# A change to a kernel

A Trainium2 kernel in raw Bass. Each change is traced through the code before it is run; then its result is given, and at the end why.

## The inputs

From the reference program:

~~~python
D_MODEL = 1024
BATCH = 1
SEQ = 512
DEPTH = 2
GRID_W = 64
CTX_LEN = 256
N_EVEN = (DEPTH + 1) // 2
N_ODD = DEPTH // 2
EPS = 1e-6
ML_HEADS = 4
ML_DK = 64
ML_DV = 128
ML_CHUNK = 64
SC_WIDTH = D_MODEL // 2
CONV_K = 3
HYB_SIZES = (ML_HEADS * ML_DK, ML_HEADS * ML_DK, ML_HEADS * ML_DV, ML_HEADS * ML_DV, 4 * ML_HEADS, SC_WIDTH, SC_WIDTH, SC_WIDTH)
HYB_IN = sum(HYB_SIZES)
HYB_OUT = ML_HEADS * ML_DV + SC_WIDTH
ATT_HEADS = 16
KV_HEADS = 4
HEAD_DIM = 64
ATT_IN = (ATT_HEADS + 2 * KV_HEADS) * HEAD_DIM
Q_BLOCK = 128
ROPE_THETA = 10000.0
MLP_HIDDEN = 4 * D_MODEL
DEPTH_2 = 1
CHUNK = 64
N_MEM = 256
SB_HEADS = 8
SB_HEAD_DIM = 64
SB_WIDTH = SB_HEADS * SB_HEAD_DIM
SB_BLOCK = 128
CONV_CH = 256
CONV_WIDTH = 31
SSM_CH = 256
SSM_GROUP = 16
SSM_GROUPS = SSM_CH // SSM_GROUP
SSM_STATE = 64
MIX_WIDTH = SB_WIDTH + CONV_CH + SSM_CH
IN_PROJ = 3 * SB_WIDTH + 2 * CONV_CH + SSM_CH
XA_HEADS = 4
XA_HEAD_DIM = D_MODEL // XA_HEADS
XA_WIDTH = XA_HEADS * XA_HEAD_DIM
def setup_inputs(seed=0):
    out = dict(first_inputs(seed))
    for name, value in second_inputs(seed + 1).items():
        if name != "x":
            out[name + "_2"] = value
    return out
def setup_inputs(seed=0):
    import zlib
    import numpy as np
    out = dict(_drawn_inputs(seed))
    spreads = {}
    factors = {'mlstm_norm_g': 6.261,
     'q_norm_g': 8.0,
     'k_norm_g': 8.0,
     'norm_mix_g_2': 6.666,
     'sb_q_norm_g_2': 8.0,
     'sb_k_norm_g_2': 8.0,
     'conv_dw_b_2': 7.826,
     'conv_ln_g_2': 8.0,
     'conv_ln_b_2': 8.0,
     'ssm_lam_re_2': 8.0,
     'ssm_lam_im_2': 3.111,
     'ssm_log_dt_2': 4.075,
     'ssm_b_re_2': 4.426,
     'ssm_b_im_2': 4.128,
     'ssm_c_re_2': 4.698,
     'ssm_c_im_2': 4.089,
     'branch_norm_g_2': 7.237,
     'norm_xa_g_2': 8.0,
     'norm_mem_g_2': 8.0,
     'xa_q_norm_g_2': 8.0,
     'xa_k_norm_g_2': 8.0,
     'norm_ffn_g_2': 8.0}
    for name, (base, spread) in spreads.items():
        noise = np.random.default_rng([zlib.crc32(name.encode()), seed]).standard_normal(out[name].shape)
        drawn = base * np.exp(spread * noise) if base else spread * noise
        out[name] = __import__('jax').numpy.asarray(drawn.astype(out[name].dtype))
    for name, factor in factors.items():
        out[name] = (out[name] * factor).astype(out[name].dtype)
    return out
~~~

## The kernel

This version passes the check below. Parts that the changes do not touch are left out, as marked.

~~~python
from contextlib import ExitStack
import numpy as np
import concourse.bass as bass
from concourse import mybir
F32 = mybir.dt.float32
F32R = mybir.dt.float32r
ALU = mybir.AluOpType
ACT = mybir.ActivationFunctionType
AX = mybir.AxisListType
P = 128
D = 1024
KC = D // P
# ... lines 13 to 15 left out
EPS = 1e-6
REG = {"c": (0, NCTX), "x": (NCTX, NT)}
# ... lines 18 to 21 left out
ATT_HEADS, KV_HEADS, HEAD_DIM = 16, 4, 64
# ... lines 23 to 39 left out
def column_numbers(spec):
# ... lines 41 to 44 left out
    numbers["total"] = at
    return numbers
PC = column_numbers([("ada_b", 96), ("n1g", 16), ("n2g", 16), ("conv_w", 12), ("mn_g", 4), ("gate_b", 4),
# ... lines 48 to 77 left out
def block_program(nc, wstream, adastream, xin, mem, cvec, pcols, consts, ropes, ssm_b, ssm_c, small, out):
    stack = ExitStack()
    with stack:
        sems = {}
        def S(name):
            if name not in sems:
                sems[name] = stack.enter_context(nc.semaphore(name))
            return sems[name]
# ... lines 86 to 106 left out
        PCT = sb("PCT", [P, PC["total"]])
# ... lines 108 to 133 left out
        PS = nc.alloc_psum_tensor("PS", [P, 8, 512], F32)
# ... lines 135 to 204 left out
        RN = tiny("RN", [P, 2, ML_HEADS])
        HS = sb("HS", [P, 6, ML_HEADS, ML_DV], offset=hb_at)
        DT = sb("DT", [P, 2, ML_HEADS, P], offset=hb_at + 12288)
        QW = sb("QW", [P, 2, 2, P], offset=hb_at + 16384)
        KW = sb("KW", [P, 2, ML_HEADS, 64], offset=hb_at + 18432)
        STATE = [sb("STATE0", [P, 2, 2 * (ML_DV + 1)], offset=hb_at + 20480),
                 sb("STATE1", [P, 2, 2 * (ML_DV + 1)], offset=arena + 67840)]
        JUNK = sb("JUNK", [P, ML_HEADS, P], offset=arena + 12288)
        SEL = [sb("SEL0", [100, ML_HEADS, 64], F32R, offset=rows_at + 1536),
               sb("SEL1", [100, ML_HEADS, 64], F32R, offset=hb_at + 22560)]
        CS = sb("CS", [P, 2, NX], offset=ada_at)
        QH = sb("QH", [P, KC, NX], F32R, offset=arena)
        QL = sb("QL", [P, KC, NX], F32R, offset=arena + 16384)
        QA = sb("QA", [P, KC, NX], offset=arena + 16384)
        KHL = sb("KHL", [P, KV_HEADS, NT], F32R, offset=arena + 32768)
        KH = sb("KH", [P, 2, NT], F32R, offset=arena + 63488)
        KL = sb("KL", [P, 2, NT], F32R, offset=cb_at)
        KA = sb("KA", [P, 2, NT], offset=cb_at)
        VH = sb("VH", [P, 6, KV_HEADS, P], F32R, offset=arena + 45056)
        VL = sb("VL", [P, 6, 256], F32R, offset=arena + 57344)
        VA = sb("VA", [P, 6, 256], offset=arena + 57344)
        R2 = sb("R2", [P, 2, NX], offset=ada_at + 4096)
        HT = sb("HT", [P, NX], offset=arena + 69632)
        def hsq(j, n):
            return X[:, 2 * (j % 2):2 * (j % 2) + n // NCTX, 0:NCTX]
        def hr(j, n):
            return X[:, 4 + 2 * (j % 2):4 + 2 * (j % 2) + n // NCTX, 0:NCTX]
        def spans(x):
            return x.rearrange("p (a n) -> p a n", n=NCTX)
        XR = sb("XR", [P, KC, NT], F32R, offset=base)
        HTL = sb("HTL", [P, NX], offset=ada_at + 6144)
        PH2 = sb("PH2", [P, 2, NT], F32R, offset=hb_at + 12288)
        PL2 = sb("PL2", [P, 2, NT], F32R, offset=hb_at + 18432)
        PA2 = sb("PA2", [P, 2, NT], offset=hb_at + 18432)
        PROBS = [(XR[:, 2 * i:2 * i + 2, 0:256], XR[:, 4 + 2 * i:6 + 2 * i, 0:256], X[:, 4 + 2 * i:6 + 2 * i, 0:256])
                 for i in range(2)]
        PROBS += [(PH2[:, :, 0:256], PL2[:, :, 0:256], PA2[:, :, 0:256])]
        QB = sb("QB", [P, 3, NX], F32R, offset=arena + 63488)
        QC = sb("QC", [P, 3, NX], F32R, offset=cb_at)
        RC = sb("RC", [P, NX], offset=cb_at + 6144)
        RD = sb("RD", [64, NX], offset=arena + 69632)
        SM = sb("SM", [P, ATT_HEADS * 4], F32R, offset=arena + 71680)
        IDR = sb("IDR", [P, P], F32R, offset=arena + 71936)
        def key_row(kv, kb):
            s = 3 * kv + kb // 2
            return H(s // 2)[:, s % 2, kb % 2 * P:(kb % 2 + 1) * P]
        def kv_of(n):
            return 2 * (n // 8) + n % 2
        def halves(x):
            return x.rearrange("p (a b) -> p a b", a=2)
        HJOBS = [(1 + c, r, KA[:, c, REG[r][0]:REG[r][1]], PC["kg"], r == "x") for c in range(2) for r in "xc"]
        HJOBS += [(3 + c, "x", QA[:, c, :], PC["qg"], True) for c in range(8)]
        HSPLIT = [(KH[:, c, REG[r][0]:REG[r][1]], KL[:, c, REG[r][0]:REG[r][1]]) for c in range(2) for r in "xc"]
# ... lines 258 to 263 stand in the diff
        SMALL = sb("SMALL", [P, 1536], offset=ada_at)
        PRM = sb("PRM", [P, 24, KC], offset=prm_at)
        KM = sb("KM", [P, KC, NCTX], offset=arena)
        VM = sb("VM", [P, 2, D], offset=arena + 8192)
        QS = sb("QS", [P, 4, NX], offset=arena + 16384)
        KS = sb("KS", [P, 4, NX], offset=arena + 24576)
        VS = sb("VS", [P, 4, NX], offset=arena + 32768)
        UU = sb("UU", [P, 2, NX], offset=arena + 40960)
        CY = sb("CY", [P, 2, NX], offset=arena + 45056)
        SQM = sb("SQM", [P, 2, NX], offset=arena + 24576)
        TB = sb("TB", [P, 4, NX], offset=arena + 28672)
        NTM = sb("NTM", [P, 3, NX], offset=arena + 53504)
        GT = sb("GT", [P, 2, NX], offset=arena + 36864)
        GR = sb("GR", [P, 2, NX], offset=arena + 67584)
        CH = sb("CH", [P, 2, NX + 32], offset=arena + 49152)
        YS = sb("YS", [P, 2, NX], offset=arena + 45056)
        SQ2 = sb("SQ2", [P, 2, NX], offset=arena + 53504)
        HR2 = sb("HR2", [P, 2, NX], offset=arena + 57600)
        HT2 = sb("HT2", [P, 2, NX], offset=arena + 61696)
        AB = sb("AB", [P, 2, 1280], offset=arena + 53504)
        SPB = sb("SPB", [P, 1280], offset=arena + 63744)
        TC = sb("TC", [P, KC, P], offset=cb_at)
        TS_ = sb("TS_", [P, KC, P], offset=cb_at + 4096)
        BT = sb("BT", [P, 2, KC, P], offset=ha_at + 8192)
        CC = sb("CC", [P, 2, KC, P], offset=ha_at + 16384)
        BX = sb("BX", [P, 2, 4, P], offset=arena + 68864)
        PX = sb("PX", [P, 2, KC, 64], offset=arena + 67840)
        DTM = sb("DTM", [P, 2, NX], offset=ha_at + 24576)
        IN = sb("IN", [P, 2, 2, NX], offset=ha_at + 28672)
        ZZ = sb("ZZ", [P, 2, NX], offset=ha_at + 38912)
        XX = sb("XX", [P, 2, NX], offset=ha_at + 43008)
        RSG = sb("RSG", [P, 3, NX], offset=arena + 61440)
        XQ = sb("XQ", [P, KC, NX], offset=arena + 16384)
        SQ3 = sb("SQ3", [P, 2, NX], offset=arena + 32768)
        HR3 = sb("HR3", [P, 2, NX], offset=arena + 36864)
        HT3 = sb("HT3", [P, 2, NX], offset=arena + 40960)
        XP = sb("XP", [P, 2, NCTX], offset=arena + 45056)
        XT = sb("XT", [P, 2, 2, NX], offset=arena + 49152)
        VB = sb("VB", [P, 2, NT], offset=arena + 61440)
        (R_DT, R_MAG, R_TH, R_COS, R_SIN, R_FR, R_FI, R_W0C, R_W7N, R_W7C, R_W7S, R_T0, R_T1, R_T2, R_T3, R_AR,
         R_AI) = range(17)
        def prm(i, c=None):
            return PRM[:, i, :] if c is None else PRM[:, i, c:c + 1]
        MIX_ORDER = [4, 5, 0, 1, 2, 3, 6, 7]
        MIX_GROUP = [0, 0, 1, 1, 1, 1, 2, 2]
        MIX_FIRST = [1, 0, 1, 0, 0, 0, 1, 0]
        MIX_LAST = [0, 1, 0, 0, 0, 1, 0, 1]
        MIX_FIRST, MIX_LAST = [bool(x) for x in MIX_FIRST], [bool(x) for x in MIX_LAST]
        MIX_DIM = [256, 512, 256]
        MIX_BANK = [4, 5, 7]
        GATE_BANK, VALUE_BANK = [7, 2], [0, 6]
        def mix_source(k):
            return CH[:, k, 0:NX] if k < 2 else QS[:, k - 2, :] if k < 6 else UU[:, k - 6, :]
        class Head:
            def __init__(self, name, jobs, sq, hr, ht):
                self.name, self.jobs, self.sq, self.hr, self.ht = name, jobs, sq, hr, ht
                self.first_square = [sum(len(j[1]) for j in jobs[:i]) for i in range(len(jobs) + 1)]
        jobs2 = [(i, [((QS if i < 4 else KS)[:, i % 4, :], PC["qs8"] if i < 4 else PC["sbkg"])], NX, C_BLK, HEAD_DIM)
# ... lines 322 to 349 left out
        def _(sp):
# ... lines 351 to 385 left out
            load(CS[:, :, :], ropes, "ropes_in")
# ... lines 387 to 435 left out
        def _(pool):
            def low(t, q=0):
                pool.wait_ge(S("w_hi"), q * 4 + t + 1)
                for half in (slice(0, TILE // 2), slice(TILE // 2, TILE)):
                    a = pool.tensor_tensor(HL[:, t % RING, 1, half], RAW[:, t % RAW_RING, half],
                                           HL[:, t % RING, 0, half].bitcast(F32), ALU.subtract)
# ... lines 442 to 461 left out
            for j, i in enumerate(CONV_ORDER):
                pool.wait_ge(S("conv_hi"), j + 1)
                pool.tensor_tensor(HB[:, i, 1, :], CO[:, i, :], HB[:, i, 0, :].bitcast(F32),
                                   ALU.subtract).then_inc(S("conv_lo"), 1)
            lows(25 + AHEAD, T_OUT1 + AHEAD)
            def head_low(j):
# ... lines 468 to 470 left out
                pool.tensor_tensor(lo, HJOBS[j][2], hi.bitcast(F32), ALU.subtract).then_inc(S("hn_low"), 1)
            head_low(6)
            for g in range(6 * ATT_HEADS):
# ... lines 474 to 477 left out
                pool.tensor_tensor(rest, full, high.bitcast(F32), ALU.subtract).then_inc(S("att_prob"), 1)
            lows(T_OUT1 + AHEAD, T_TURNS)
            linked = [0]
            def link(ins):
                linked[0] += 1
                ins.then_inc(S("pool_link"), 1)
                pool.wait_ge(S("pool_link"), linked[0])
# ... lines 485 to 494 left out
            def turn_sums(wide):
                c1, s1 = TC[:, :, wide:2 * wide], TS_[:, :, wide:2 * wide]
                tt(c1, c1, PX[:, 0, :, 0:wide], ALU.subtract)
# ... lines 498 to 501 left out
                tt(prm(R_W7C), prm(R_T0), prm(R_T1), ALU.subtract)
# ... lines 503 to 518 left out
        def _(pe):
# ... lines 520 to 619 left out
            def keep_clock(n, bk=4):
                for _ in range(n):
                    pe.matmul(PS[:, bk, 0:NCTX], const(C_ONE), CST[:, 0:2, :].rearrange("p n m -> p (n m)"), start=True, stop=True)
            def norm_sum(n, regions, squares=None):
# ... lines 624 to 629 left out
                if n != "0a":
                    keep_clock(2 if len(blocks) > 4 else 1)
# ... lines 632 to 636 left out
            def norm_spread(n, regions):
                if n != "0a":
                    keep_clock(2)
# ... lines 640 to 645 left out
                if n != "0a":
                    keep_clock(6 if n in ("0b", "1a") else 4)
# ... lines 648 to 780 left out
                if i == 8:
                    norm_spread("0a", "cx")
            for g in range(3):
                ada_columns(g)
            ready = norm_ready("0a")
            t = 0
            gemm_pair(t, "cx", H, ready=ready)
            for i in range(2, 5):
                gemm(t + i, "cx", H)
            t += 5
            gemm_banks(t, 4, (2, 3, 0, 1, 4, 5), (2, 3, 0, 1, 5, 6))
            t += 4
            for i in range(16):
                gemm(t, "cx", H)
                t += 1
                if i == 2:
                    key_turns()
                if i == 4:
                    row_turns()
            turn = mlstm()
            ready = None
            def mix0_ready(k):
                if k == 4 + CONV_ORDER[1]:
                    turn(4)
                if k == 0:
                    turn(5)
                if k < 4:
                    pe.wait_ge(S("mix0_lo"), 6)
                else:
                    pe.wait_ge(S("conv_lo"), CONV_ORDER.index(k - 4) + 1)
            gemm_pair(t, "cx", H, ready=mix0_ready, order=[4 + i for i in CONV_ORDER[:2]] + [0, 1, 2, 3] + [4 + i for i in CONV_ORDER[2:]])
            for j in range(2, 8):
                gemm(t + j, "cx", H)
            t += 8
            mlp(0, t, "cx")
            t += 64
            norm_sum("1a", "cx")
            norm_spread("1a", "cx")
            gemm_wide(t, 2, 256, range(6), (0, 1, 2, 3, 4, 7), ready=norm_ready("1a"))
            t += 2
            def head_sum(j):
                lo, hi = REG[HJOBS[j][1]]
                pe.wait_ge(S("hn_square"), j + 1)
                if j == 0:
                    pe.wait_ge(S("free_V"), freed_by["V"][t])
                if j >= 2:
                    pe.wait_ge(S("hn_scaled"), j - 1)
                pe.matmul(spans(PS[:, 5 + 2 * (j % 2), 0:hi - lo]), const(C_BLK), hsq(j, hi - lo),
                          start=True, stop=True).then_inc(S("hn_sum"), 1)
            for i in range(1, SLOTS + 1):
                if i < SLOTS:
                    gemm(t, ["c", "x"] if i < 3 else "x", H)
                    t += 1
# ... lines 834 to 840 stand in the diff
            pe.wait_ge(S("act_once"), ACT_ONCE["att_fixed"])
            def rows_read(v):
                if v >= 0 and v % 5 == 4:
                    pe.wait_ge(S("att_shift"), v // 5 + 1)
                elif v >= 0:
                    pe.wait_ge(S("att_max"), 4 * (v // 5) + v % 5 + 1)
            def att_rows(n, b):
                v = 5 * n + b
                if b == 0:
                    pe.wait_ge(S(f"q_in{n % 3}"), 48 * (n // 3 + 1))
                rows_read(v - 2)
                for bk, lo, hi in ((0, 0, 512), (1, 512, NT)):
                    mm = pe.matmul(PS[:, 2 * (v % 2) + bk, 0:hi - lo], QB[:, n % 3, b * P:(b + 1) * P],
                                   KHL[:, kv_of(n), lo:hi], start=True, stop=True)
                mm.then_inc(S("att_rows"), 1)
            def att_turn(n):
                pe.wait_ge(S("att_max"), 4 * n + 4)
                for b in range(4):
                    mm = pe.matmul(PS[0:1, 2 * (n % 2), b * P:(b + 1) * P], SM[:, 4 * n + b:4 * n + b + 1],
                                   IDR[:, :], start=True, stop=True)
                mm.then_inc(S("att_turn"), 1)
            def att_scores(n, kb):
                g, kv = 6 * n + kb, kv_of(n)
                if g >= 2:
                    pe.wait_ge(S("att_exp"), g - 1)
                dst = PS[:, 4 + g % 2, :]
                pe.matmul(dst, KHL[:, kv, kb * P:(kb + 1) * P], QB[:, n % 3, :], start=True, stop=False)
                if kb == 0:
                    pe.wait_ge(S("att_shift"), n + 1)
                pe.matmul(dst, key_row(kv, kb), QC[:, n % 3, :], start=False, stop=True).then_inc(S("att_scores"), 1)
            def att_values(g):
                n, kb = g // 6, g % 6
                kv = kv_of(n)
                high, rest, _ = PROBS[g % 3]
                if kb == 0 and n >= 2:
                    pe.wait_ge(S("att_out"), n - 1)
                dst = halves(PS[:, 6 + n % 2, :])
                pe.wait_ge(S("att_ph"), g + 1)
                pe.matmul(dst, VH[:, kb, kv, :], high, start=(kb == 0), stop=False)
                pe.matmul(halves(PS[0:64, 6 + n % 2, :]), VL[:, kb, 64 * kv:64 * kv + 64], high,
                          start=False, stop=(kb == 5), skip_group_check=True)
                pe.wait_ge(S("att_prob"), g + 1)
                pe.matmul(dst, VH[:, kb, kv, :], rest, start=False, stop=(kb == 5)).then_inc(S("att_values"), 1)
            for b in range(4):
                att_rows(0, b)
            att_turn(0)
            for b in range(2):
                att_rows(1, b)
            for g in range(6 * ATT_HEADS):
                n, kb = g // 6, g % 6
                att_scores(n, kb)
                if g >= 3:
                    att_values(g - 3)
# ... lines 894 to 1126 left out
        def _(act):
            def high(t, q=0):
# ... lines 1129 to 1133 left out
                act.activation(HL[:, t % RING, 0, :], RAW[:, t % RAW_RING, :], ACT.Copy).then_inc(S("w_hi"), 1)
# ... lines 1135 to 1137 left out
            def evac(t, regions, dst, func=ACT.Copy, scale=1.0, sem="free_A"):
# ... lines 1139 to 1147 left out
            def rsqrt(parts, n, sem):
                for r, total in parts:
                    a = act.activation(r, total, ACT.Ln, scale=1.0 / n, bias=EPSC[:, 0:1])
# ... lines 1151 to 1158 left out
            def norm_high(n, k, regions, bias):
                act.wait_ge(S("norm_scaled"), of_norm(n, "scaled", k + 1))
                for r in regions:
# ... lines 1162 to 1164 left out
                    a = act.activation(H(k)[:, 0, lo:hi], norm_buffer(k)[:, lo:hi], ACT.Identity if bias else ACT.Copy, **f)
# ... lines 1166 to 1209 left out
            act.activation(CB[:, :, :], PS[:, 0:4, :].rearrange("p (v b) n -> p v (b n)", v=2),
                           ACT.Copy).then_inc(S("c_rows_read"), 1)
            norm_root("0a", "cx")
            for g in range(3):
# ... lines 1214 to 1216 left out
                act.activation(ROW[:, g * ADA_ROWS * P:(g + 1) * ADA_ROWS * P], PS[0:2, ROW_BANK[g], :],
                               ACT.Copy).then_inc(S("act_once"), 1)
# ... lines 1219 to 1229 left out
            for i in range(4):
# ... lines 1231 to 1240 left out
                if i == 2:
                    act.wait_ge(S("gate_rows"), 2)
                    act.activation(A8[0:36, :], RA[:, :], ACT.Copy).then_inc(S("row_hi"), 1)
                if i == 3:
                    act.wait_ge(S("dve_once"), ONCE["v_ones"])
                    for j, (b, bk) in enumerate(((2, 2), (3, 3), (0, 0), (1, 1), (4, 5), (5, 6))):
# ... lines 1247 to 1250 left out
                        a = act.activation(V1[:, b, :, 0:ML_DV], by_head(PS[:, bk, :]), ACT.Copy)
                    a.then_inc(S("free_V"), 4)
            for i in range(4):
# ... lines 1254 to 1259 left out
                if i == 0:
# ... lines 1261 to 1263 left out
                    for j in range(3):
                        a = act.activation(KTOK[:, 2 * j:2 * j + 2, :, :].rearrange("p b h n -> p (b h n)"), PS[:, 4 + j, :], ACT.Copy)
                    a.then_inc(S("act_once"), 1)
                if i == 1:
# ... lines 1268 to 1271 left out
                    act.activation(RHO[:, :, :, :], PS[:, 7, 96:120].rearrange("p (d c b) -> p d c b", d=2, c=2),
                                   ACT.Copy).then_inc(S("act_once"), 1)
                    act.wait_ge(S("gate_rows"), 4)
                    act.activation(M8[0:36, :], RM[:, :], ACT.Copy).then_inc(S("row_hi"), 1)
                    act.activation(RA[:, :], RA[:, :], ACT.Exp).then_inc(S("act_once"), 1)
                if i == 2:
                    act.wait_ge(S("gate_rows"), 5)
                    act.wait_ge(S("act_once"), ACT_ONCE["row_exp"])
                    act.activation(E8[0:36, :], RA[:, :], ACT.Copy).then_inc(S("row_hi"), 1)
                if i == 3:
                    act.wait_ge(S("gate_rows"), 6)
                    act.activation(NIDR[:, :], const(C_ID), ACT.Copy, scale=-1.0)
                    act.activation(SEL[0][:, :, :], T8[0:100, 0, :].unsqueeze(2).to_broadcast([100, ML_HEADS, 64]), ACT.Copy)
                    for d in range(2):
                        a = act.activation(MASKR[:, d, :], const(C_MF if d == 0 else C_MB), ACT.Copy)
# ... lines 1287 to 1296 left out
            def first_half(n):
                d, b = ML_STEPS[n]
                act.wait_ge(S("inverse"), n + 1)
                for h in range(ML_HEADS):
                    a = act.activation(HS[:, b, h, :], numerators()[:, h // 2, h % 2, 0:ML_DV], ACT.Copy,
# ... lines 1302 to 1315 left out
                act.wait_ge(S("h_rsqrt"), 2 * i + 1)
                act.activation(RT[:, i % 2, :], RT[:, i % 2, :], ACT.Exp, scale=-0.5).then_inc(S("h_rsqrt"), 1)
            def high_h(i):
                b = ML_STEPS[DONE[i]][1]
                act.wait_ge(S("h_out"), i + 1)
                act.activation(HA[:, :, 0, tok(b)], HS[:, b, :, :], ACT.Copy).then_inc(S("h_hi"), 1)
            def high_conv(i):
                act.activation(HB[:, i, 0, :], CO[:, i, :], ACT.Copy).then_inc(S("conv_hi"), 1)
            act.wait_ge(S("tile_done"), 25)
            for s in range(N_ML + 3):
                if s < N_ML:
                    decays(s)
                if s == 0:
                    act.activation(SEL[1][:, :, :], T8[0:100, 1, :].unsqueeze(2).to_broadcast([100, ML_HEADS, 64]),
                                   ACT.Copy).then_inc(S("act_once"), 1)
                if 1 <= s <= N_ML and not SECOND[s - 1]:
                    first_half(s - 1)
                if s == N_ML:
                    act.wait_ge(S("summed"), N_ML)
                    act.wait_ge(S("state_new"), states_until(N_ML))
                    for i in CONV_ORDER[:2]:
                        high_conv(i)
                if s - 1 in DONE:
                    squares(DONE.index(s - 1))
                if s - 3 in DONE:
                    high_h(DONE.index(s - 3))
            act.wait_ge(S("mix0_lo"), 6)
            for i in CONV_ORDER[2:]:
                high_conv(i)
            t = 25
            for i in range(8):
                tile(t)
                square("0b", i, 0, NT, "x_new", of_norm("0a", "x_new", i + 1))
                t += 1
            norm_root("0b", "cx")
            norm("0b", "cx", shift((0, 3)))
            mlp(0, t, "cx", "1a")
            t += 64
            norm_root("1a", "cx")
            norm("1a", "cx", shift((1, 0)))
            tile(t)
            tile(t + 1)
            t += 2
            def head_rsqrt(j):
                lo, hi = REG[HJOBS[j][1]]
                act.wait_ge(S("hn_sum"), j + 1)
                if j >= 2:
                    act.wait_ge(S("hn_scaled"), j - 1)
                r = hr(j, hi - lo)
                rsqrt([(r, spans(PS[:, 5 + 2 * (j % 2), 0:hi - lo]))], HEAD_DIM, "hn_rsqrt")
                act.wait_ge(S("hn_rsqrt"), 3 * j + 1)
                act.activation(r, r, ACT.Exp, scale=-0.5).then_inc(S("hn_rsqrt"), 1)
                act.wait_ge(S("hn_rsqrt"), 3 * j + 2)
# ... lines 1369 to 1374 stand in the diff
                               ACT.Copy).then_inc(S("act_once"), 1)
            def fixed_keys(k):
                act.activation(H(k)[64:P, :, 0:256], const(C_ID)[64:P, 64:65].unsqueeze(1).to_broadcast([64, 2, 256]), ACT.Copy)
            def fixed_queries():
                act.activation(IDR[:, :], const(C_ID), ACT.Copy)
                act.wait_ge(S("k_in"), 16 * 5 * KV_HEADS)
                act.activation(QC[64:P, :, :], const(C_ID)[64:P, 0:1].unsqueeze(1).to_broadcast([64, 3, NX]),
                               ACT.Copy).then_inc(S("act_once"), 1)
            def head_high(j):
                act.wait_ge(S("hn_ready"), j + 1)
                act.activation(HSPLIT[j][0], HJOBS[j][2], ACT.Copy).then_inc(S("hn_high"), 1)
            for i in range(1, SLOTS + 2):
                if i < SLOTS:
                    tile(t)
                    for j, (slot, r, dst, g, _) in enumerate(HJOBS):
                        if slot != i:
                            continue
                        src = bank(t % 2, r)
                        if j >= 2:
                            act.wait_ge(S("hn_sum"), j - 1)
                        act.activation(dst, src, ACT.Copy, scale=pc(g))
                        a = act.activation(hsq(j, dst.shape[-1]), spans(src), ACT.Square)
                        a.then_inc(S("hn_square"), 1)
                    act.wait_ge(S("hn_square"), sum(x[0] <= i for x in HJOBS))
                    act.sem_inc(S("free_A"), 1)
                    t += 1
                for j, job in enumerate(HJOBS):
                    if job[0] == i - 1:
                        head_rsqrt(j)
                if i == 1:
                    values_high()
                if 4 <= i < 10:
                    fixed_keys(i - 4)
                for j, job in enumerate(HJOBS[:-1]):
                    if job[0] == i - 3:
                        head_high(j)
                if i == SLOTS:
                    fixed_queries()
            def att_exp(g):
                high, _, full = PROBS[g % 3]
                act.wait_ge(S("att_scores"), g + 1)
                if g >= 3:
                    act.wait_ge(S("att_values"), g - 2)
                act.activation(full, halves(PS[:, 4 + g % 2, :]), ACT.Exp, scale=HEAD_DIM ** -0.5).then_inc(S("att_exp"), 1)
                act.wait_ge(S("att_exp"), g + 1)
                act.activation(high, full, ACT.Copy).then_inc(S("att_ph"), 1)
            def att_high(c):
                act.wait_ge(S("att_out"), 2 * c + 2)
                act.activation(H(c)[:, 0, NCTX:NT], RC[:, :], ACT.Copy).then_inc(S("att_high"), 1)
            for g in range(6 * ATT_HEADS):
                att_exp(g)
                n = g // 6
                if g % 6 == 3 and n == LATE_HIGH:
                    head_high(len(HJOBS) - 1)
# ... lines 1429 to 1441 left out
            def head_evac(hd, t, s, reg="x"):
# ... lines 1443 to 1449 left out
                act.activation(dst, bank(t % 2, reg), ACT.Copy, scale=pc(g))
# ... lines 1451 to 1453 left out
            def heads_rsqrt(hd, j):
# ... lines 1455 to 1458 left out
                rsqrt([(hd.hr[:, j % 2, 0:n], PS[:, 5 + 2 * (j % 2), 0:n])], dim, hd.name + "_rsqrt")
                act.wait_ge(S(hd.name + "_rsqrt"), (3 if hd is HEADS2 else 2) * j + 1)
                act.activation(hd.hr[:, j % 2, 0:n], hd.hr[:, j % 2, 0:n], ACT.Exp,
                               scale=-0.5).then_inc(S(hd.name + "_rsqrt"), 1)
                if hd is HEADS2:
                    act.wait_ge(S(hd.name + "_rsqrt"), 3 * j + 2)
                    act.activation(hd.ht[:, j % 2, 0:n], hd.hr[:, j % 2, 0:n], ACT.Square).then_inc(S(hd.name + "_rsqrt"), 1)
            norm_root("2a", "x")
            norm("2a", "x", None)
            for i in range(2):
                tile(t)
                act.activation(UU[:, i, :], bank(t % 2, "x"), ACT.Copy).then_inc(S("free_A"), 1)
# ... lines 1471 to 1478 left out
            for i in range(17):
# ... lines 1480 to 1483 left out
                else:
# ... lines 1485 to 1487 left out
                    for b in range(4):
# ... lines 1489 to 1492 left out
                        a = act.activation(VS[:, b, :], PS[:, b, :], ACT.Copy)
# ... lines 1494 to 1521 left out
            for g in range(4):
                act.wait_ge(S("bt_done"), g + 1)
                act.activation(BT[:, g // 2, 4 * (g % 2):4 * (g % 2) + 4, :],
                               PS[:, 4 + g % 2, :].rearrange("p (c n) -> p c n", n=P), ACT.Copy).then_inc(S("bt_ready"), 1)
# ... lines 1526 to 1565 left out
            def mix_high(k):
                act.wait_ge(S("mix_scaled"), k + 1)
                act.activation(H(MIX_ORDER[k])[:, 0, NCTX:NT], TB[:, k % 4, :], ACT.Copy).then_inc(S("mix_hi"), 1)
# ... lines 1569 to 1608 left out
            def xa_turned(n):
# ... lines 1610 to 1613 left out
                act.activation(XT[:, h % 2, :, b * P:(b + 1) * P], PS[:, 2 + n % 2, 0:NCTX].rearrange("p (k q) -> p k q", k=2),
                               ACT.Copy).then_inc(S("xa_turned"), 1)
            def xa_high(h):
                act.wait_ge(S("xa_values"), h + 1)
                for dc in range(2):
                    act.activation(H(2 * h + dc)[:, 0, NCTX:NT], PS[:, 4 + 2 * (h % 2) + dc, :],
                                   ACT.Copy).then_inc(S("xa_high"), 1)
# ... lines 1621 to 1643 left out
            def group(t, q, n, before):
                for j in range(n):
# ... lines 1646 to 1649 left out
                    act.activation(T2[:, j % 2, x], src, ACT.Copy)
# ... lines 1651 to 1653 left out
                    act.activation(HID[:, j, 0, x], VB[:, j % 2, x], ACT.Copy).then_inc(S("hid_hi"), 1)
# ... lines 1655 to 1661 left out
        def _(dve):
            linked = [0]
            def link(ins):
                linked[0] += 1
                ins.then_inc(S("dve_link"), 1)
                dve.wait_ge(S("dve_link"), linked[0])
            def newton(parts, n):
                for r, total, t in parts:
# ... lines 1670 to 1672 left out
            def newton_squared(parts, n):
                for r, total, t in parts:
                    a = dve.scalar_tensor_tensor(t, total, n * EPS, t, ALU.add, ALU.mult)
                link(a)
                for r, total, t in parts:
                    a = dve.scalar_tensor_tensor(r, t, 3.0 * n, r, ALU.subtract, ALU.mult)
                link(a)
            def refined(out, a, r, n):
                return dve.scalar_tensor_tensor(out, a, -0.5 / n, r, ALU.mult, ALU.mult)
# ... lines 1682 to 1689 left out
            def norm_root(n, regions):
# ... lines 1691 to 1695 left out
                link(dve.scalar_tensor_tensor(t, PS[:, 5, b], D * EPS, t, ALU.add, ALU.mult))
                dve.scalar_tensor_tensor(r, t, 3.0 * D, r, ALU.subtract, ALU.mult).then_inc(S("norm_root"), 1)
# ... lines 1698 to 1706 left out
            def norm_low(n, k, regions, bias):
                dve.wait_ge(S("norm_hi"), of_norm(n, "hi", k + 1))
                for r in regions:
                    lo, hi = REG[r]
                    high = H(k)[:, 0, lo:hi].bitcast(F32)
                    if bias:
                        a = dve.scalar_tensor_tensor(H(k)[:, 1, lo:hi], norm_buffer(k)[:, lo:hi], bias(k, "xc".index(r)),
                                                     high, ALU.add, ALU.subtract)
                    else:
                        a = dve.tensor_tensor(H(k)[:, 1, lo:hi], norm_buffer(k)[:, lo:hi], high, ALU.subtract)
# ... lines 1717 to 1751 left out
            def mlp(layer, t0, regions, next_norm):
                lo, hi = span(regions)
                free0 = freed_by["V"][t0]
                def quarter(q):
                    def low(j):
                        dve.wait_ge(S("hid_v"), q * 8 + 32 * layer + j + 1)
                        dve.wait_ge(S("hid_hi"), q * 8 + 32 * layer + j + 1)
                        dve.tensor_tensor(HID[:, j, 1, lo:hi], T2[:, j % 2, lo:hi],
                                          HID[:, j, 0, lo:hi].bitcast(F32), ALU.subtract).then_inc(S("hid_ready"), 1)
# ... lines 1761 to 1832 left out
            dve.memset(EPSC[:, :], EPS).then_inc(S("dve_once"), 1)
# ... lines 1834 to 1844 left out
            link(ts(prm(R_T3), prm(R_T3), 12582912.0, None, ALU.subtract, ALU.bypass))
# ... lines 1846 to 1857 left out
            ts(prm(R_AR), prm(R_AR), 1.0, None, ALU.subtract, ALU.bypass)
# ... lines 1859 to 1867 left out
            link(tt(prm(R_FI), prm(R_FI), prm(R_T3), ALU.subtract))
# ... lines 1869 to 1911 left out
            link(dve.scalar_tensor_tensor(RM[:, :], RM[:, :], 0.0, RB[:, :], ALU.min, ALU.subtract))
# ... lines 1913 to 1927 left out
            dve.tensor_tensor(RA[:, :], RA[:, :], RB[:, :], ALU.subtract).then_inc(S("gate_rows"), 1)
# ... lines 1929 to 1939 left out
            dve.tensor_tensor(RHOW[:, :], MU[:, 0, :], MU[:, 1, :], ALU.subtract)
# ... lines 1941 to 1943 left out
            link(dve.tensor_tensor(A8[64:100, :], RA[:, :], A8[0:36, :].bitcast(F32), ALU.subtract))
            dve.tensor_tensor(blocks(RA[:, :]), blocks(RA[:, :]), MU[:, 1, :].unsqueeze(2).to_broadcast([36, 6, P]),
                              ALU.subtract).then_inc(S("gate_rows"), 1)
            for i in range(4):
# ... lines 1948 to 1971 left out
                if i == 1:
                    dve.wait_ge(S("act_once"), ACT_ONCE["cols_read"])
                    dve.tensor_tensor(blocks(RA[:, :]), MU[:, 0, :].unsqueeze(2).to_broadcast([36, 6, P]), blocks(RM[:, :]),
                                      ALU.subtract).then_inc(S("gate_rows"), 1)
                    dve.wait_ge(S("row_hi"), 2)
                    dve.tensor_tensor(M8[64:100, :], RM[:, :], M8[0:36, :].bitcast(F32),
                                      ALU.subtract).then_inc(S("gate_rows"), 1)
                if i == 2:
                    dve.wait_ge(S("row_hi"), 3)
                    dve.tensor_tensor(E8[64:100, :], RA[:, :], E8[0:36, :].bitcast(F32),
                                      ALU.subtract).then_inc(S("gate_rows"), 1)
# ... lines 1983 to 2035 left out
                                  ALU.mult).then_inc(S("h_norm"), 1)
            def gated(i):
                b = ML_STEPS[DONE[i]][1]
                dve.wait_ge(S("h_turn"), i + 1)
                dve.tensor_tensor(HS[:, b, :, :], by_head(PS[:, TURN_BANK[i], :]), OG[:, :, tok(b)], ALU.mult).then_inc(S("h_out"), 1)
            def low_h(i):
                b = ML_STEPS[DONE[i]][1]
                dve.wait_ge(S("h_hi"), i + 1)
                dve.tensor_tensor(HA[:, :, 1, tok(b)], HS[:, b, :, :], HA[:, :, 0, tok(b)].bitcast(F32),
                                  ALU.subtract).then_inc(S("mix0_lo"), 1)
            dve.wait_ge(S("tile_done"), 25)
            dve.wait_ge(S("ada_done"), 2 * (40 - ADA_PE))
            for d in range(2):
                a = dve.memset(STATE[d][:, :, :], 0.0)
            link(a)
            for s in range(N_ML + 3):
                if s < N_ML:
                    weights(s)
                if s == 2:
                    out_gate(3)
                if 1 <= s <= N_ML:
                    inverse(s - 1)
                    if SECOND[s - 1]:
                        second_half(s - 1)
                    state(s - 1)
                if s - 2 in DONE:
                    normed(DONE.index(s - 2))
                if s - 3 in DONE:
                    gated(DONE.index(s - 3))
                    low_h(DONE.index(s - 3))
            modulation(0, ADA_FIRST, 40)
            t = 25
            residual_tiles(t, "cx", (0, 2), "0a", "0b")
            gains(0, 4, PC["n2g"])
            norm_root("0b", "cx")
            norm("0b", "cx", shift((0, 3)))
            for i in (46, 47):
                ada(i)
            modulation(0, 40, ADA_CHUNKS)
            t += 8
            mlp(0, t, "cx", "1a")
            t += 64
            modulation(1, 0, ADA_CHUNKS)
            gains(1, 1, PC["n1g"] + KC)
            norm_root("1a", "cx")
            norm("1a", "cx", shift((1, 0)))
            dve.wait_ge(S("tile_done"), t + 2)
            for i, bk in enumerate((0, 1, 2, 3, 4, 7)):
                a = dve.tensor_copy(VA[:, i, :], PS[:, bk, 0:256])
            a.then_inc(S("free_V"), 2)
            t += 2
            dve.wait_ge(S("ropes_in"), 16)
            def head_scale(j):
# ... lines 2089 to 2107 stand in the diff
                if part == 0:
                    link(dve.stream_shuffle(HTL[:, :], dst, SWAP))
                elif part == 1:
                    link(dve.tensor_tensor(HTL[:, :], HTL[:, :], CS[:, 1, :], ALU.mult))
                elif part == 2:
                    link(dve.tensor_tensor(dst, dst, CS[:, 0, :], ALU.mult))
                else:
                    dve.tensor_tensor(dst, dst, HTL[:, :], ALU.add).then_inc(S("hn_ready"), 1)
            def head_low(j):
                dve.wait_ge(S("hn_high"), j + 1)
                hi, lo = HSPLIT[j]
                dve.tensor_tensor(lo, HJOBS[j][2], hi.bitcast(F32), ALU.subtract).then_inc(S("hn_low"), 1)
            va, vl = (v[:, :, :].rearrange("p b (k d) -> p b k d", d=64) for v in (VA, VL))
            dve.wait_ge(S("act_once"), ACT_ONCE["v_high"])
            dve.tensor_tensor(vl, va, VH[:, :, :, 0:64].bitcast(F32), ALU.subtract).then_inc(S("dve_once"), 1)
            n_jobs = len(HJOBS)
            for i in range(n_jobs):
                head_scale(i)
                if i:
                    head_rope(i - 1)
                    dve.sem_inc(S("hn_ready"), 1)
                if 3 <= i < 9:
                    head_low(i - 3)
            dve.wait_ge(S("act_once"), ACT_ONCE["att_fixed"])
            def att_max(n, b):
                u = 4 * n + b
                dve.wait_ge(S("att_rows"), u + 1)
                at_ = 2 * ((5 * n + b) % 2)
                src = PS[:, at_:at_ + 2, :].rearrange("p b n -> p (b n)")[:, 0:NT]
                dve.reduce_max(SM[:, u:u + 1], src, AX.X).then_inc(S("att_max"), 1)
            def att_shift(n):
                dve.wait_ge(S("att_turn"), n + 1)
                if n >= 3:
                    dve.wait_ge(S("att_scores"), 6 * (n - 2))
                dve.tensor_scalar(QC[64:65, n % 3, :], PS[0:1, 2 * (n % 2), :], -1.0, None,
                                  ALU.mult).then_inc(S("att_shift"), 1)
            def att_out(n):
                p = slice(64 * (n % 2), 64 * (n % 2) + 64)
                dve.wait_ge(S("att_values"), 6 * n + 6)
                if n:
                    dve.wait_ge(S("att_out"), n)
                link(dve.reciprocal(RD[:, :], PS[64:P, 6 + n % 2, :]))
                dve.tensor_tensor(RC[p, :], PS[0:64, 6 + n % 2, :], RD[:, :], ALU.mult).then_inc(S("att_out"), 1)
            def att_low(c):
                dve.wait_ge(S("att_high"), c + 1)
                dve.tensor_tensor(H(c)[:, 1, NCTX:NT], RC[:, :], H(c)[:, 0, NCTX:NT].bitcast(F32),
                                  ALU.subtract).then_inc(S("att_low"), 1)
                dve.wait_ge(S("att_low"), c + 1)
            for b in range(4):
                att_max(0, b)
            att_shift(0)
            for b in range(2):
                att_max(1, b)
            for n in range(ATT_HEADS):
# ... lines 2162 to 2172 left out
                if n in LATE_ROPE:
                    dve.wait_ge(S("att_out"), n)
                    rope_part(len(HJOBS) - 1, LATE_ROPE.index(n))
# ... lines 2176 to 2187 left out
            def heads_scale(hd, j):
                _, parts, n, _, dim = hd.jobs[j]
                parts_of = [(hd.hr[:, j % 2, 0:n], PS[:, 5 + 2 * (j % 2), 0:n], hd.ht[:, j % 2, 0:n])]
# ... lines 2191 to 2196 left out
                for dst, _ in parts:
                    a = refined(dst, dst, hd.hr[:, j % 2, 0:n], dim)
# ... lines 2199 to 2219 left out
            def discretize(g):
# ... lines 2221 to 2230 left out
                dve.tensor_tensor(b[0], b[0], BX[:, 0], ALU.subtract)
# ... lines 2232 to 2273 left out
            for c in range(2):
                a = refined(CY[:, c, :], CY[:, c, :], HT2[:, 0, :], 256)
# ... lines 2276 to 2297 left out
            def turn_in(c):
# ... lines 2299 to 2304 left out
                link(dve.tensor_tensor(into[:, 1], into[:, 1], DTM[:, 0, :], ALU.subtract))
            def state(c):
# ... lines 2307 to 2309 left out
                for s in range(4):
# ... lines 2311 to 2315 left out
                    if s < 3:
                        zr, zi = (ZZ[:, i, (s + 1) * P - 1:(s + 1) * P] for i in range(2))
                        done(re)
                        turned = mark(dve.tensor_scalar(prm(R_T0)[:, 0:2], PRM[:, R_W7C:R_W7C + 2, c], zr, None, ALU.mult))
                        done(turned)
# ... lines 2321 to 2328 left out
                dve.tensor_tensor(XX[:, 0, :], XX[:, 0, :], DTM[:, 1, :], ALU.subtract)
                dve.scalar_tensor_tensor(XX[:, 1, :], XX[:, 1, :], -1.0, DTM[:, 0, :], ALU.mult,
                                         ALU.subtract).then_inc(S("states"), 1)
# ... lines 2332 to 2357 left out
            def mix_root(g):
                n = MIX_DIM[g]
                dve.wait_ge(S("mix_rsqrt"), 3 * g + 3)
                link(dve.scalar_tensor_tensor(NTM[:, g, :], PS[:, MIX_BANK[g], :], n * EPS, NTM[:, g, :], ALU.add, ALU.mult))
                link(dve.scalar_tensor_tensor(RSG[:, g, :], NTM[:, g, :], 3.0 * n, RSG[:, g, :], ALU.subtract, ALU.mult))
# ... lines 2363 to 2368 left out
            def mix_low(k):
                m = MIX_ORDER[k]
                dve.wait_ge(S("mix_hi"), k + 1)
                dve.tensor_tensor(H(m)[:, 1, NCTX:NT], TB[:, k % 4, :], H(m)[:, 0, NCTX:NT].bitcast(F32),
                                  ALU.subtract).then_inc(S("mix_lo"), 1)
            def gate(c):
                dve.wait_ge(S("glu_exp"), 3 * c + 3)
                link(dve.scalar_tensor_tensor(GT[:, c, :], GT[:, c, :], 1.0, GR[:, c, :], ALU.add, ALU.mult))
                link(dve.scalar_tensor_tensor(GR[:, c, :], GT[:, c, :], 2.0, GR[:, c, :], ALU.subtract, ALU.mult))
# ... lines 2378 to 2416 left out
            def last_head(part):
                r, total, sq = HR3[:, 1, :], PS[:, 7, :], HT3[:, 0, :]
# ... lines 2419 to 2421 left out
                elif part == 1:
                    link(dve.scalar_tensor_tensor(sq, total, 256 * EPS, sq, ALU.add, ALU.mult))
                elif part == 2:
                    link(dve.scalar_tensor_tensor(r, sq, 3.0 * 256, r, ALU.subtract, ALU.mult))
                elif part == 3:
                    link(refined(XQ[:, 6, :], XQ[:, 6, :], r, 256))
                else:
                    refined(XQ[:, 7, :], XQ[:, 7, :], r, 256).then_inc(S("hq_scaled"), 1)
# ... lines 2430 to 2439 left out
            def xa_low(h):
                for dc in range(2):
                    k = 2 * h + dc
                    dve.wait_ge(S("xa_high"), k + 1)
                    dve.tensor_tensor(H(k)[:, 1, NCTX:NT], PS[:, 4 + 2 * (h % 2) + dc, :],
                                      H(k)[:, 0, NCTX:NT].bitcast(F32), ALU.subtract).then_inc(S("xa_low"), 1)
# ... lines 2446 to 2461 left out
            def group(t, q, n, before):
                def low(j):
                    dve.wait_ge(S("hid_hi"), q * 8 + 64 + before + j + 1)
                    dve.tensor_tensor(HID[:, j, 1, x], VB[:, j % 2, x], HID[:, j, 0, x].bitcast(F32),
                                      ALU.subtract).then_inc(S("hid_ready"), 1)
# ... lines 2467 to 2547 left out
def parameter_columns(x):
    c = np.zeros((P, PC["total"]), np.float32)
# ... lines 2550 to 2594 left out
def rope_tables():
    half = HEAD_DIM // 2
# ... lines 2597 to 2599 left out
    d = np.arange(P) % HEAD_DIM
# ... lines 2601 to 2633 left out
~~~

## The check

Each version is built for the chip and then run in the instruction-level simulator with its race detector on. The run must end, and the outputs must be finite and agree with the reference within bounds. A version can fail by a data race, a semaphore race, a deadlock, NaN or inf, wrong values, a read of memory that it has not written, or a refusal by the build. The simulator fills memory that was never written with NaN and refuses most reads of bytes that still belong to an earlier tile.

## Change 1, to the kernel above

~~~diff
--- before.py
+++ after.py
@@ -258,6 +258,7 @@
         HSPLIT += [(QH[:, c, :], QL[:, c, :]) for c in range(8)]
         ROPED = [sum(x[4] for x in HJOBS[:j]) for j in range(len(HJOBS) + 1)]
         SLOTS = 11
+        ROPE_BANK, ROPE_SUM = [4, 6], 2
         LATE_ROPE = [1, 3, 5, 7]
         LATE_HIGH = 8
         LATE_LOW = [1, 3, 5, 7, 9]
@@ -834,7 +835,7 @@
                 for j, job in enumerate(HJOBS):
                     if job[0] == i - 1:
                         head_sum(j)
-            keep_clock(20)
+            keep_clock(20, 0)
             pe.wait_ge(S("hn_scaled"), len(HJOBS))
             pe.wait_ge(S("dve_once"), ONCE["v_split"])
             pe.wait_ge(S("k_in"), 16 * 5 * KV_HEADS)
@@ -1369,6 +1370,9 @@
                 act.activation(spans(R2[:, j % 2, 0:hi - lo]), r, ACT.Square).then_inc(S("hn_rsqrt"), 1)
             def values_high():
                 act.wait_ge(S("free_V"), freed_by["V"][T_OUT1 - 10])
+                act.wait_ge(S("ropes_in"), 16)
+                for i in range(2):
+                    act.activation(PS[:, ROPE_BANK[i], :], CS[:, i, :], ACT.Copy)
                 act.activation(VH[:, :, :, 64:P], const(C_ONE)[:, 0:64].unsqueeze(1).unsqueeze(1).to_broadcast([P, 6, KV_HEADS, 64]),
                                ACT.Copy)
                 act.activation(VH[:, :, :, 0:64], VA[:, :, :].rearrange("p b (k d) -> p b k d", d=64),
@@ -2089,19 +2093,20 @@
                 _, r, dst, _, _ = HJOBS[j]
                 n = dst.shape[-1]
                 dve.wait_ge(S("hn_rsqrt"), 3 * j + 3)
-                r, t2 = hr(j, n), spans(R2[:, j % 2, 0:n])
-                link(dve.scalar_tensor_tensor(t2, spans(PS[:, 5 + 2 * (j % 2), 0:n]), HEAD_DIM * EPS, t2, ALU.add, ALU.mult))
-                link(dve.scalar_tensor_tensor(r, t2, 3.0 * HEAD_DIM, r, ALU.subtract, ALU.mult))
-                refined(spans(dst), spans(dst), r, HEAD_DIM).then_inc(S("hn_scaled"), 1)
+                r, t2, total = hr(j, n), spans(R2[:, j % 2, 0:n]), spans(PS[:, 5 + 2 * (j % 2), 0:n])
+                link(dve.scalar_tensor_tensor(total, total, HEAD_DIM * EPS, t2, ALU.add, ALU.mult))
+                link(dve.scalar_tensor_tensor(total, total, 3.0 * HEAD_DIM, r, ALU.subtract, ALU.mult))
+                refined(spans(dst), spans(dst), total, HEAD_DIM).then_inc(S("hn_scaled"), 1)
             def head_rope(j):
                 _, r, dst, _, rope = HJOBS[j]
                 if not rope:
                     return
                 dve.wait_ge(S("hn_scaled"), j + 1)
                 link(dve.stream_shuffle(HT[:, :], dst, SWAP))
-                dve.tensor_tensor(HT[:, :], HT[:, :], CS[:, 1, :], ALU.mult)
-                link(dve.tensor_tensor(dst, dst, CS[:, 0, :], ALU.mult))
-                dve.tensor_tensor(dst, dst, HT[:, :], ALU.add).then_inc(S("hn_roped"), 1)
+                turned = PS[:, ROPE_SUM, :] if j < len(HJOBS) - 2 else HT[:, :]
+                dve.tensor_tensor(turned, HT[:, :], PS[:, ROPE_BANK[1], :], ALU.mult)
+                link(dve.tensor_tensor(dst, dst, PS[:, ROPE_BANK[0], :], ALU.mult))
+                dve.tensor_tensor(dst, dst, turned, ALU.add).then_inc(S("hn_roped"), 1)
                 dve.wait_ge(S("hn_roped"), ROPED[j] + 1)
             def rope_part(j, part):
                 dst = HJOBS[j][2]
~~~

### Trace

1. The hunks in order.
   - Setup adds `ROPE_BANK, ROPE_SUM = [4, 6], 2`, which are PSUM bank numbers.
   - PE: `keep_clock(20)` becomes `keep_clock(20, 0)`, so twenty dummy matmuls move from bank 4 to bank 0, columns 0:256.
   - ACT: `values_high` gains a wait on `ropes_in` and two copies, CS[:,0] to bank 4 and CS[:,1] to bank 6.
   - DVE `head_scale`: both Newton results now land in `total` (bank 5 or 7) rather than in R2 and X.
   - DVE `head_rope`: the tables come from banks 4 and 6, and the rotated product goes to bank 2 for j < 10 and to HT otherwise.

2. Job numbers. HJOBS has 4 key jobs (slot 1: x, c; slot 2: x, c) and 8 query jobs in slots 3 to 10, so len is 12. Tiles run: 25 tiles, 8, 64 and the wide pair give t = 99 for slot 1 and t = 108 for slot 10. The printed DVE loop calls `head_rope(0)` to `head_rope(10)`. Job 11 is roped later by `rope_part`, which still reads `CS` in SBUF.

3. Are the new operands legal? The Trainium skill's PSUM page says a VectorE instruction may take only one tensor input from PSUM, a second being read as zeros.
   - `(total, total, HEAD_DIM * EPS, t2, ...)`: total is PSUM, t2 is R2 in SBUF.
   - `(total, total, 3.0 * HEAD_DIM, r, ...)`: r lies in X.
   - `refined(spans(dst), spans(dst), total, ...)`: dst is KA or QA in SBUF.
   - In the rope: HT with bank 6, dst with bank 4, dst with `turned`.
   
   Each has at most one PSUM input. All PSUM outputs are F32, as the write rule wants. Roped jobs are x only, so n = 512 and each whole-bank row matches in shape.

4. Is the arithmetic kept? Before, t2 = (total + nε)·t2, then r = (t2 − 3n)·r, then dst·(−0.5/n)·r. Now the same two results pass through total, and R2 and r are read unchanged as ACT left them. Each of the two steps into total is elementwise, in place, and followed by `link`. The values agree.

5. Could bank 5 or 7 be overwritten while total still carries the factor? Job 0 uses bank 5, job 1 bank 7, job 2 bank 5. `head_sum(2)` has `pe.wait_ge(S("hn_scaled"), j - 1)` = 1, and that increment sits on `refined`, the last reader of total. For j = 11 the wait is 10, met by job 9, the previous user of bank 7. On the ACT side, the Ln that reads total precedes the third `hn_rsqrt` increment, and DVE waits for `3 * j + 3` before writing. R2 and the `hr` part of X are rewritten by ACT for job j only after `hn_scaled` j − 1, so their moved reads are covered too.

6. Who writes banks 4 and 6 before the first rope? The ACT copies carry no increment. The last VH copy behind them carries `act_once`, and DVE executes `dve.wait_ge(S("act_once"), ACT_ONCE["v_high"])` before its job loop. The skill calls the ScalarE queue strict FIFO, so the later completion covers the earlier copies. Their source is covered by `act.wait_ge(S("ropes_in"), 16)`, the value DVE already uses.

7. Can the ACT write meet an earlier user of bank 4 or 6? The wide V gemm used banks 0, 1, 2, 3, 4, 7, read by DVE's six `tensor_copy`s. The last carries `free_V`, and `values_high` waits for `freed_by["V"][T_OUT1 - 10]`, with T_OUT1 − 10 = 99, the same index as the wait in `head_sum(0)`. Norm work comes before that gemm. Head sums use only banks 5 and 7, and the only printed keep_clock after that gemm has moved to bank 0.

8. Can the new ACT wait deadlock? DVE already waits for `ropes_in` before `head_scale(0)`. The SP lines leading to the CS load are left out; a load that needed ACT progress past slot 1 would hang, but nothing printed shows one. This stays a residual doubt.

9. Bank 2 against the running gemms. The body of `bank` is left out. The V code after t = 4 takes banks 2, 3 first and then 0, 1, which suggests pairs {2s, 2s+1}. The second block's `GATE_BANK, VALUE_BANK = [7, 2], [0, 6]` avoids 1 and 3, which suggests x in the odd bank and c in the even one. Then t = 99 puts c in bank 2 and t = 100 puts c in bank 0; slots 3 to 10 are x only and use banks 1 and 3. First trip: `head_rope(0)` follows `head_scale(1)`, which waits for `hn_rsqrt` 6; ACT reaches that after both reads of job 1's c source, so bank 2 is free. On a different mapping bank 2 would race, but the printed lines point the other way.

10. Bank 0 and `keep_clock(20, 0)`. It follows `head_sum(11)`, which waits for `hn_square` 12. ACT's squares of all twelve jobs are then done, so no ACT read of any gemm bank is pending. `att_rows(0, 0)` writes bank 0 next on the same engine.

11. Attention entering the borrowed banks. PE waits for `hn_scaled` 12 only, and `head_rope(10)` runs after `head_scale(11)`, so the overlap matters.
    - Bank 2: `att_rows(0, 1)` has v = 1 and writes banks 2 and 3. `head_rope(9)` ran at i = 10 and ended on `dve.wait_ge(S("hn_roped"), ROPED[j] + 1)` before `head_scale(11)`, so it is over by `hn_scaled` 12. `head_rope(10)` is the one that could collide, and `j < len(HJOBS) - 2` is 10 < 10, false, so it uses HT.
    - Bank 4: `att_scores(0, 0)` is its first writer. Ahead of it on PE stands `att_turn(0)` with `pe.wait_ge(S("att_max"), 4 * n + 4)`. DVE issues `att_max(0, ·)` only after `head_rope(10)` has passed its `hn_roped` wait. Ordered.
    - Bank 6: `att_values(0)` comes later still, with start=True at kb = 0.

12. Order inside `head_rope`. The product into `turned` is unlinked, followed by a linked multiply and then the add. The link waits for the later instruction, and the VectorE queue is strict FIFO, so the product is complete before the add. Its input HT is linked after the shuffle. The next job's shuffle follows the `hn_roped` wait, so HT and bank 2 are not reused early.

13. Weighing. No certain fault was found, and semaphore counts are unchanged. The riskiest new access is DVE's read of bank 4 in `head_rope(10)` against PE's `att_scores(0, 0)`, closed by `pe.wait_ge(S("att_max"), 4 * n + 4)` in `att_turn(0)`. What remains is the unseen `bank` mapping for bank 2 (a race) and the unseen SP order (a hang). The forecast is a pass.

Verdict before the run: it passes the check (chance of passing: 87 in 100).

### Result

The version passed the check. It also gave the right result on a Trainium2 chip.

## Why change 1 passed

A near version failed with a data race:

~~~text
PsumBankConflict: PSUM bank conflict (core 0): DVE WRITE(PS) and the earlier PE WRITE(PS) both use PSUM bank 0, partitions 0-31, and nothing orders them: the earlier instruction is PE instruction #5549 and engine DVE is only synchronized with PE instructions through #5528.
Prior Instruction I-7693 :  PE Matmult wait:S[q_in0]>=48 out=[dt.float32@PS_set:[[4096, 128], [1, 512]]] in=[dt.float32r@KHL_115_set:[[3072, 128], [1, 512]], dt.float32r@QB_129_set:[[1536, 128], [1, 128]]] start_tensor_calc=True stop_tensor_calc=True tile_size=(128, 128) tile_position=(0, 0) 
[cut]
~~~

From that version to this one:

~~~diff
--- before.py
+++ after.py
@@ -259,5 +259,5 @@
         ROPED = [sum(x[4] for x in HJOBS[:j]) for j in range(len(HJOBS) + 1)]
         SLOTS = 11
-        ROPE_BANK, ROPE_SUM = [4, 6], 0
+        ROPE_BANK, ROPE_SUM = [4, 6], 2
         LATE_ROPE = [1, 3, 5, 7]
         LATE_HIGH = 8
@@ -836,5 +836,5 @@
                     if job[0] == i - 1:
                         head_sum(j)
-            keep_clock(20, 2)
+            keep_clock(20, 0)
             pe.wait_ge(S("hn_scaled"), len(HJOBS))
             pe.wait_ge(S("dve_once"), ONCE["v_split"])
@@ -2104,7 +2104,8 @@
                 dve.wait_ge(S("hn_scaled"), j + 1)
                 link(dve.stream_shuffle(HT[:, :], dst, SWAP))
-                link(dve.tensor_tensor(PS[:, ROPE_SUM, :], HT[:, :], PS[:, ROPE_BANK[1], :], ALU.mult))
+                turned = PS[:, ROPE_SUM, :] if j < len(HJOBS) - 2 else HT[:, :]
+                dve.tensor_tensor(turned, HT[:, :], PS[:, ROPE_BANK[1], :], ALU.mult)
                 link(dve.tensor_tensor(dst, dst, PS[:, ROPE_BANK[0], :], ALU.mult))
-                dve.tensor_tensor(dst, dst, PS[:, ROPE_SUM, :], ALU.add).then_inc(S("hn_roped"), 1)
+                dve.tensor_tensor(dst, dst, turned, ALU.add).then_inc(S("hn_roped"), 1)
                 dve.wait_ge(S("hn_roped"), ROPED[j] + 1)
             def rope_part(j, part):
~~~

The tightest place is the last rope of the DVE job loop. In trip i = 11 `head_scale(11)` raises `hn_scaled` to 12, and only then does `head_rope(10)` run. PE's `pe.wait_ge(S("hn_scaled"), len(HJOBS))` asks for 12, so `att_rows(0, b)` may fill banks 0 to 3 while that rope is still running.

The line that keeps this right is `turned = PS[:, ROPE_SUM, :] if j < len(HJOBS) - 2 else HT[:, :]`: with 12 jobs, 10 < 10 is false, so job 10 stays in SBUF. `head_rope(9)` ends on its `hn_roped` wait before `head_scale(11)`, so its use of bank 2 precedes 12.

The near version had `ROPE_SUM` 0 and sent the product of every `head_rope` call that ropes there. Its message names a DVE write and PE's I-7693, a matmul from KHL and QB waiting `S[q_in0]>=48`, both in bank 0. That fits `att_rows(0, 0)`; the DVE instruction is not named, but the repair changes no DVE write to bank 0 except the product in `head_rope`, and the ropes up to job 9 end before `hn_scaled` 12, so it is the product of `head_rope(10)`. Moving to bank 2 alone would leave `att_rows(0, 1)`, v = 1, exposed (not run).

The rule, from the message and the PSUM page, is that two engines may not use one bank and quadrant unordered.

The trace in hindsight. Step 11 decided it: it found `head_rope(10)` as the one rope that attention can overtake, and closed it with 10 < 10.

Step 7 is false where it says "the same index as the wait in `head_sum(0)`". Slot 1 is t = 99, but `head_sum(0)` is called in trip i = 2, after the tile at 100 and `t += 1`, so it reads `freed_by["V"][101]`. The value of `T_OUT1` is not printed either, so its 99 is an inference.

Step 9 rested on a guessed `bank` mapping; step 8 left the SP order open. The pass settles that neither broke this run, without confirming the guessed mapping. The chip run gave the right result.

To carry over. When scratch moves into a PSUM bank that a later phase writes, check whether the last iteration using it finishes before the semaphore value that admits the later phase; here the count was raised by the next job's scale, ahead of the previous job's rope.
